# A change to a kernel

A Trainium2 kernel in Tile. Each change is traced through the code before it is run; then its result is given, and at the end why.

## The inputs

From the reference program:

~~~python
D_MODEL = 1024
BATCH = 1
SEQ = 256
DEPTH = 2
N_MIXERS = 4
HEAD_DIM = 64
N_HEADS_GROUP = D_MODEL // (N_MIXERS * HEAD_DIM)
GROUP_WIDTH = N_HEADS_GROUP * HEAD_DIM
MIX_WIDTH = N_MIXERS * GROUP_WIDTH
Q_BLK = 128
GRID_W = 64
NA_ROWS = 8
NA_COLS = 16
DIFF_QK_DIM = HEAD_DIM // 2
DIL_PATTERNS = ((128, 1), (512, 4), (2048, 16))
MLA_Q_RANK = D_MODEL // 4
MLA_KV_RANK = D_MODEL // 8
MLA_NOPE = HEAD_DIM
MLA_ROPE = HEAD_DIM // 2
MLA_V = HEAD_DIM
ROPE_THETA = 10000.0
T5_BUCKETS = 32
T5_MAX_DIST = 1024
T5_HEADS = 2 * N_HEADS_GROUP
D_FF = ((8 * D_MODEL + 3 * 256 - 1) // (3 * 256)) * 256
IN_WIDTH = 9 * GROUP_WIDTH + MLA_Q_RANK + MLA_KV_RANK + MLA_ROPE
EPS = 1e-6
SB_HEADS = D_MODEL // HEAD_DIM
SW_Q_HEADS = D_MODEL // HEAD_DIM
SW_KV_HEADS = max(1, SW_Q_HEADS // 8)
SW_GROUP = SW_Q_HEADS // SW_KV_HEADS
SW_IN = (SW_Q_HEADS + 2 * SW_KV_HEADS) * HEAD_DIM
WINDOW = 128
BLOCK = 128
ROPE_THETA_2 = 500000.0
ROT_DIM = HEAD_DIM // 4
N_MIXERS_2 = 2
def setup_inputs(seed=0):
    out = dict(first_inputs(seed))
    for name, value in second_inputs(seed + 1).items():
        if name != "x":
            out[name + "_2"] = value
    return out
def setup_inputs(seed=0):
    import zlib
    import numpy as np
    out = dict(_drawn_inputs(seed))
    spreads = {}
    factors = {'na_rpb': 3.742,
     'mla_q_norm': 8.0,
     'mla_kv_norm': 5.839,
     'norm_gains_2': 2.668,
     'sw_q_gain_2': 8.0,
     'sw_k_gain_2': 8.0,
     'sw_sinks_2': 125.171}
    for name, (base, spread) in spreads.items():
        noise = np.random.default_rng([zlib.crc32(name.encode()), seed]).standard_normal(out[name].shape)
        drawn = base * np.exp(spread * noise) if base else spread * noise
        out[name] = __import__('jax').numpy.asarray(drawn.astype(out[name].dtype))
    for name, factor in factors.items():
        out[name] = (out[name] * factor).astype(out[name].dtype)
    return out
~~~

## The kernel

This version passes the check below. Parts that the changes do not touch are left out, as marked.

~~~python
import math
from contextlib import ExitStack
import numpy as np
import concourse.bass as bass
import concourse.tile as tile
from concourse import mybir
from concourse._compat import with_exitstack
F32 = mybir.dt.float32
F32R = mybir.dt.float32r
BF16 = mybir.dt.bfloat16
I32 = mybir.dt.int32
AF = mybir.ActivationFunctionType
ALU = mybir.AluOpType
PSUM = bass.MemoryType.PSUM
D = 1024
S = 256
DEPTH = 2
NF = 22
DFF = NF * 128
EPS = 1e-6
NEG = -1e30
STAGES = 99
UNITS_PER_CHUNK = 2
def weight_units():
    units = []
    def add(key, name, idx, k0, nk, c0, nc):
        units.append((key, name, idx, k0, nk, c0, nc))
    def ffn(tag, gate, up, down):
        def dn(f):
            add((tag, "d", f), down[0], down[1], f, 1, 0, D)
# ... lines 31 to 42 left out
    def qkv(tag, name, idx, qc, kc, vc, parts="vqk"):
        for part in parts:
            if part == "v":
                for j in range(2):
                    add((tag, "v", j), name, idx, 4 * j, 4, vc, 256)
            else:
                c = qc if part == "q" else kc
                for j in range(2):
                    add((tag, part, j), name, idx, 0, 8, c + 128 * j, 128)
    for l in range(DEPTH):
        for j in range(4):
            add((("low", l), j), "w_in", (l,), 2 * j, 2, 2304, 416)
        for m, parts in ((1, "v"), (None, ""), (1, "qk"), (0, "vqk"), (2, "vqk")):
            if m is None:
                add((("uq", l), 0), "w_uq", (l,), 0, 2, 0, 384)
                add((("ukv", l), 0), "w_ukv", (l,), 0, 1, 0, 512)
            else:
                b = 768 * m
                qkv(("mix", l, m), "w_in", (l,), b, b + 256, b + 512, parts)
# ... lines 62 to 64 left out
    for i in range(DEPTH):
        n = "ffn_w_gate_up_2"
        ffn(("ffn2", i, 0), (n, (i, 0), 0), (n, (i, 0), DFF), ("ffn_w_down_2", (i, 0)))
        if i == 0:
            for g, parts in ((0, "v"), (1, "v"), (0, "qk"), (1, "qk"), (2, "vqk"), (3, "vqk")):
                qkv(("sb", g), "sb_w_in_2", (0,), 256 * g, D + 256 * g, 2 * D + 256 * g, parts)
            for k in range(8):
                add((("sbo",), k), "sb_w_out_2", (0,), k, 1, 0, D)
        else:
            for g in (4, 0, 1, 2, 3):
                for j in range(2):
# ... lines 76 to 80 left out
C_ID = 0
C_NA = C_ID + 128
C_SW = C_NA + 64
C_NU = C_SW + 384
C_RQ = C_NU + 128
C_RK = C_RQ + 64
C_IF = C_RK + 64
C_END = C_IF + 8
C_SB = C_END
C_LC = C_SB + 384
C_ALL = C_LC + 384
R_QG = 0
R_KG = 64
R_SI = 128
R_LA = 144
R_MQ = R_LA + 256
R_MK = R_MQ + 512
R_SU = R_MK + 256
R_END = R_SU + 128
# ... lines 100 to 127 left out
def t5_buckets():
    rel = np.arange(-255, 256)
    n = np.abs(rel)
    large = 8 + (np.log(np.maximum(n, 1) / 8) / math.log(128) * 8).astype(np.int64)
    return np.where(rel > 0, 16, 0) + np.where(n < 8, n, np.minimum(large, 15))
def two_pi_parts():
    parts, rest = [], 2 * math.pi
    for _ in range(4):
        m, e = math.frexp(rest)
        part = math.ldexp(math.floor(m * 256), e - 8)
        parts.append(part)
        rest -= part
    parts.append(float(np.float32(rest)))
    return parts
@with_exitstack
def kernel_body(ctx: ExitStack, tc: tile.TileContext, x_in, wst, gains, rows, pos, rpb, t5, cst_in, out):
    nc = tc.nc
    PE, ACT, DVE, POOL = nc.tensor, nc.scalar, nc.vector, nc.gpsimd
    pc = ctx.enter_context(tc.tile_pool(name="const", bufs=1))
    wk = ctx.enter_context(tc.tile_pool(name="work", bufs=2))
    pp = ctx.enter_context(tc.tile_pool(name="psum", bufs=4, space=PSUM))
    units = weight_units()
    chunks = []
    at = 0
    slot = []
# ... lines 153 to 161 left out
    raw = {}
    split = {}
    done = {"load": 0, "split": 0}
    held = [False]
    RAW_BUFS, W_BUFS, LIVE = 3, 7, 6
    def load_chunk(c):
        off, n = chunks[c]
        t = wk.tile([128, n], F32, name="raw", tag="raw", bufs=RAW_BUFS)
        nc.sync.dma_start(out=t, in_=wst[off:off + 128 * n].rearrange("(p n) -> p n", p=128))
        raw[c] = t
    def loads_to(c):
        while done["load"] <= min(c, len(chunks) - 1):
            load_chunk(done["load"])
            done["load"] += 1
    def split_piece(n, engine):
        ch, o, w = slot[n]
        loads_to(ch + RAW_BUFS - 1)
        hi = wk.tile([128, w], F32R, name="wh", tag="wh", bufs=W_BUFS)
        lo = wk.tile([128, w], F32R, name="wl", tag="wl", bufs=W_BUFS)
        src = raw[ch][:, o:o + w]
        ACT.activation(out=hi, in_=src, func=AF.Copy)
        engine.tensor_tensor(out=lo, in0=src, in1=hi.bitcast(F32), op=ALU.subtract)
        split[n] = (hi, lo)
        if n + 1 == len(slot) or slot[n + 1][0] != ch:
            del raw[ch]
    def ahead(n, engine=None):
        while done["split"] <= min(n, len(units) - 1):
            split_piece(done["split"], engine or DVE)
            done["split"] += 1
    def unit(key):
        n = index[key]
        ahead(n)
        return split[n]
    def pump(live=None, engine=None):
        while not held[0] and len(split) < (live or LIVE) and done["split"] < len(units):
            ahead(done["split"], engine)
    def free(key):
        del split[index[key]]
        pump()
    cst = pc.tile([128, C_END], F32, name="cst")
    row = pc.tile([128, R_END], F32, name="row")
    x = pc.tile([128, 2, D], F32, name="x")
    hh = pc.tile([128, 2, 8, 128], F32R, name="hh")
    hl = pc.tile([128, 2, 8, 128], F32R, name="hl")
    ident = cst[:, C_ID:C_ID + 128]
    zero = pc.tile([128, 1], F32, name="zero")
    mhalf = pc.tile([128, 8], F32, name="mhalf")
    maskb = pc.tile([128, 384], BF16, name="maskb")
    identb = pc.tile([128, 128], BF16, name="identb")
    bias_d = pc.tile([128, 4, 384], F32, name="bias_d")
    bias_c = pc.tile([128, 4, 384], F32, name="bias_c")
    lam = pc.tile([128, 2], F32, name="lam")
    rope = pc.tile([128, 2, 2, 8], F32, name="rope")
    def small(w, name):
        return wk.tile([128, w], F32, name=name, tag=name, bufs=3)
    def gbank(name):
        return pp.tile([128, 512], F32, name=name, tag="g", bufs=4)
    def dbank(name):
        return pp.tile([128, 512], F32, name=name, tag="d", bufs=4)
    def bc(ap, shape):
        return ap.to_broadcast(shape)
    def rsqrt_guess(v, w, div):
        h, y = small(8, "rh")[:, :w], small(8, "ry")[:, :w]
        POOL.tensor_tensor(out=y, in0=v, in1=mhalf[:, :w], op=ALU.pow)
        DVE.tensor_scalar(out=h, in0=v, scalar1=-0.5, scalar2=None, op0=ALU.mult)
        return y, h, div
    def rsqrt_step(y, h, div, w):
        t, z = small(8, "rt")[:, :w], small(8, "rz")[:, :w]
        f = div ** 0.5
        if w == 1:
            DVE.scalar_tensor_tensor(out=t, in0=y, scalar=h, in1=y, op0=ALU.mult, op1=ALU.mult)
        else:
            DVE.tensor_tensor(out=t, in0=y, in1=y, op=ALU.mult)
            DVE.tensor_tensor(out=t, in0=t, in1=h, op=ALU.mult)
        DVE.tensor_scalar(out=t, in0=t, scalar1=f, scalar2=1.5 * f, op0=ALU.mult, op1=ALU.add)
        DVE.tensor_tensor(out=z, in0=t, in1=y, op=ALU.mult)
        return z
    def rsqrt(v, w, div):
        return rsqrt_step(*rsqrt_guess(v, w, div), w)
    gain_t = {}
    gain_n = [0]
    def gains_to(n):
        while gain_n[0] <= min(n, 10):
            t = wk.tile([128, D], F32, name="gb", tag="gb", bufs=2)
            nc.sync.dma_start(out=t, in_=gains[gain_n[0]:gain_n[0] + 1, :].broadcast_to([128, D]))
            gain_t[gain_n[0]] = t
            gain_n[0] += 1
    def x_rstd(i):
        ss = small(2, "ss")
        for j in range(2):
            jk = wk.tile([128, 512], F32, name="junk", tag="t", bufs=3)
            ACT.activation(out=jk, in_=x[:, i, j * 512:(j + 1) * 512], func=AF.Square, accum_out=ss[:, j:j + 1])
        v = small(1, "sv")
        DVE.tensor_scalar(out=v, in0=ss[:, 0:1], scalar1=ss[:, 1:2], scalar2=EPS * D, op0=ALU.add, op1=ALU.add)
        return rsqrt(v, 1, D)
    xns = {}
    def norm_pre(n, i):
        r = x_rstd(i)
        for j in range(2):
            xn = wk.tile([128, 512], F32, name="xn", tag="p", bufs=3)
            sl = slice(j * 512, (j + 1) * 512)
            DVE.scalar_tensor_tensor(out=xn, in0=x[:, i, sl], scalar=r, in1=gain_t[n][:, sl], op0=ALU.mult, op1=ALU.mult)
            xns[i, j] = xn
        if i == 1:
            del gain_t[n]
            gains_to(n + 2)
    def norm_post(i):
        for j in range(2):
            xn = xns.pop((i, j))
            ps = gbank("tp")
            for k in range(4):
                PE.transpose(ps[:, k * 128:(k + 1) * 128], xn[:, k * 128:(k + 1) * 128], ident)
            hilo(ps, hh[:, i, 4 * j:4 * j + 4, :].rearrange("p k t -> p (k t)"),
                 hl[:, i, 4 * j:4 * j + 4, :].rearrange("p k t -> p (k t)"))
    def finish(i, banks, scale, nxt):
        for j in range(2):
            residual(i, j, banks[i][j], scale)
        if nxt == 4:
# ... lines 280 to 283 left out
            nxt = 5
        if nxt is not None:
            norm_pre(nxt, i)
        else:
            for j in range(2):
                sl = slice(j * 512, (j + 1) * 512)
                nc.sync.dma_start(out=out[0, i * 128:(i + 1) * 128, sl], in_=x[:, i, sl])
    def residual(i, j, ps, scale=None):
        sl = slice(j * 512, (j + 1) * 512)
        if scale is None:
            DVE.tensor_tensor(out=x[:, i, sl], in0=ps, in1=x[:, i, sl], op=ALU.add)
        else:
            DVE.scalar_tensor_tensor(out=x[:, i, sl], in0=ps, scalar=scale, in1=x[:, i, sl], op0=ALU.mult, op1=ALU.add)
    def mm3(ps, lh, ll, rh, rl, first, last):
        PE.matmul(ps, lhsT=lh, rhs=rh, start=first, stop=False)
        PE.matmul(ps, lhsT=ll, rhs=rh, start=False, stop=False)
        PE.matmul(ps, lhsT=lh, rhs=rl, start=False, stop=last)
    def gemm_a(key, ps):
        wh, wl = unit(key)
        for k in range(8):
            sl = slice(k * 128, (k + 1) * 128)
            mm3(ps, wh[:, sl], wl[:, sl], hh[:, :, k, :], hl[:, :, k, :], k == 0, k == 7)
            if k == 3:
                yield
        free(key)
        yield
    def gemm_b(keys, outs, n, nk, tiles=(0, 1)):
        for i in tiles:
            for u, key in enumerate(keys):
                wh, wl = unit(key)
                for kk in range(nk):
                    k = u * nk + kk
                    sl = slice(kk * n, (kk + 1) * n)
                    mm3(outs[i], hh[:, i, k, :], hl[:, i, k, :], wh[:, sl], wl[:, sl], k == 0, k == 7)
                if i == 1:
                    free(key)
                yield
    def rows_product(key, ah, al, banks, i, first=False, last=False, halves=(0, 1)):
        wh, wl = unit(key)
        tk = slice(i * 128, (i + 1) * 128)
        for j in halves:
            sl = slice(j * 512, (j + 1) * 512)
            mm3(banks[i][j], ah[:, tk], al[:, tk], wh[:, sl], wl[:, sl], first, last)
        if i == 1 and 1 in halves:
            free(key)
    SKEW = 5
    def rows_steps(keys, acts, scale, nxt):
        banks = [[dbank("o") for _ in range(2)] for _ in range(2)]
        n = len(keys)
        def ready(c):
            while acts(c) is None:
                yield "wait"
# ... lines 336 to 346 left out
        held[0] = True
# ... lines 348 to 351 left out
        held[0] = False
        pump(W_BUFS, POOL)
        held[0] = True
        for c in range(n - SKEW + 1, n - 2):
            rows_product(keys[c], *acts(c), banks, 1)
            if c == n - SKEW + 1:
                held[0] = False
                pump(W_BUFS, POOL)
                held[0] = True
        rows_product(keys[n - 2], *acts(n - 2), banks, 1, halves=(0,))
        rows_product(keys[n - 1], *acts(n - 1), banks, 1, last=True, halves=(0,))
        if nxt is not None:
            norm_post(0)
        rows_product(keys[n - 2], *acts(n - 2), banks, 1, halves=(1,))
        rows_product(keys[n - 1], *acts(n - 1), banks, 1, last=True, halves=(1,))
        finish(1, banks, scale, nxt)
        held[0] = False
        pump()
    def hilo(src, hi, lo):
        ACT.activation(out=hi, in_=src, func=AF.Copy)
        DVE.tensor_tensor(out=lo, in0=src, in1=hi.bitcast(F32), op=ALU.subtract)
    def act_tiles():
        return (wk.tile([128, 256], F32R, name="ah", tag="ah", bufs=8),
                wk.tile([128, 256], F32R, name="al", tag="al", bufs=8))
    def drain(gen):
        for _ in gen:
            pass
    def ffn(tag, scale, nxt):
        if tag == ("ffn", 0):
            load_hank(1)
        acts = {}
        heads = [gbank("gu") for _ in range(2)]
# ... lines 384 to 390 left out
        for i in range(2):
            sg = wk.tile([128, 256], F32, name="sg", tag="sg", bufs=2)
# ... lines 393 to 397 left out
        def steps(n):
            for _ in range(n):
                next(down, None)
        for f in range(2, NF):
            ps = gbank("gu")
            drain(gemm_a((tag, "g", f), ps[:, 0:256]))
            if f == 2:
                pt = gbank("aT")
                for i in range(2):
                    for g in range(2):
                        PE.transpose(pt[:, g * 256 + i * 128:g * 256 + (i + 1) * 128], sgs[i][:, g * 128:(g + 1) * 128], ident)
                for g in range(2):
                    acts[g] = act_tiles()
                    hilo(pt[:, g * 256:(g + 1) * 256], *acts[g])
            if f == 3:
                steps(2)
            if f == 12 and tag == ("ffn", 0):
                na_bias(1)
            drain(gemm_a((tag, "u", f), ps[:, 256:512]))
            sg = wk.tile([128, 256], F32, name="sg", tag="sg", bufs=2)
            ACT.activation(out=sg, in_=ps[:, 0:256], func=AF.Silu)
            DVE.tensor_tensor(out=sg, in0=ps[:, 256:512], in1=sg, op=ALU.mult)
            acts[f] = act_tiles()
            hilo(sg, *acts[f])
            if 3 <= f < NF - 1:
                steps(2)
                acts.pop(f - 4, None)
        drain(down)
    def pipeline(tasks, fill, rate, lag=1):
        n = len(tasks)
        fill.rate = rate
        for t in range(n + 2 * lag):
            if t < n:
                tasks[t][0]()
            fill()
            if 0 <= t - 2 * lag < n:
                tasks[t - 2 * lag][2]()
            fill()
            if 0 <= t - lag < n:
                tasks[t - lag][1]()
            fill()
    class Filler:
        def __init__(self, gen):
            self.gen = gen
            self.seen = set()
            self.credit = 0.0
            self.rate = 1.0
        def step(self):
            v = next(self.gen, "end")
            if v == "end":
                return None
            if v is not None:
                self.seen.add(v)
            return v != "wait"
        def __call__(self, n=None):
            self.credit = min(self.credit + (self.rate if n is None else n), 3.0)
            while self.credit >= 1.0:
                self.credit -= 1.0
                if not self.step():
                    break
        def until(self, mark):
            while mark not in self.seen:
                assert self.step() is not None, mark
    def softmax_rows(ps, widths, t, mn, p, sm, bias, start=None):
        for b, (sl, bb) in enumerate(zip(widths, bias)):
            DVE.tensor_tensor_reduce(out=t[:, sl], in0=ps[:, sl], in1=bb, scale=-1.0,
                                     scalar=1e30 if start is None else start,
                                     op0=ALU.add, op1=ALU.min, accum_out=mn[:, b:b + 1])
            ACT.activation(out=p[:, sl], in_=t[:, sl], func=AF.Exp, scale=-1.0, bias=mn[:, b:b + 1],
                           accum_out=sm[:, b:b + 1])
    HALVES = (slice(0, 256), slice(256, 512))
    def transposed_p(p, n):
        ps = gbank("pT")
        return ps
    na_t, hanks = {}, {}
    def load_hank(l):
        hanks[l] = []
        for h in range(4):
            t = wk.tile([128, 6, 64], F32, name="hank", tag="qk", bufs=6)
            for rl in range(2):
                nc.sync.dma_start(out=t[rl * 64:(rl + 1) * 64],
                                  in_=bass.AP(rpb.tensor, rpb.offset + ((l * 4 + h) * 15 + 5 - rl) * 127,
                                              [[1, 64], [127, 6], [1, 64]]))
            hanks[l].append(t)
    def na_bias(l):
        na_t[l] = []
        for h in range(4):
            t = wk.tile([128, 6, 64], F32, name="na", tag="na", bufs=4)
            DVE.tensor_tensor(out=t, in0=hanks[l][h][:, :, ::-1],
                              in1=cst[:, C_NA:C_NA + 64].unsqueeze(1).to_broadcast([128, 6, 64]), op=ALU.add)
            na_t[l].append(t)
    def first_attention(l, nxt):
        marks = {}
        vt, qt, kt = {}, {}, {}
        mix = {k: None for k in range(8)}
        def qkv_fill(m, scale):
            ps = dbank("v")
            yield from gemm_b([(("mix", l, m), "v", j) for j in range(2)], [ps[:, 0:256], ps[:, 256:512]], 256, 4)
            t = wk.tile([128, 2, 256], F32, name="v", tag="v", bufs=3)
            ACT.activation(out=t.rearrange("p a b -> p (a b)"), in_=ps, func=AF.Copy)
            vt[m] = t
            for part, store in (("q", qt), ("k", kt)):
                ps = dbank(part)
                for j in range(2):
                    yield from gemm_a((("mix", l, m), part, j), ps[:, j * 256:(j + 1) * 256])
                t = wk.tile([128, 2, 256], F32, name="qk", tag="qk", bufs=6)
                ACT.activation(out=t.rearrange("p a b -> p (a b)"), in_=ps, func=AF.Copy,
                               scale=scale if part == "q" else 1.0)
                store[m] = t
            yield ("qkv", m)
        def out_fill():
            while mix[2] is None:
                yield "wait"
            order = (6, 7, 2, 3, 0, 1, 4, 5)
            yield from rows_steps([(("wo", l), k) for k in order], lambda c: mix[order[c]], None, nxt)
            yield "out"
        def all_fill():
            yield from qkv_fill(1, 32.0 ** -0.5)
            yield from qkv_fill(0, 0.125)
            yield from qkv_fill(2, 0.125)
            yield from out_fill()
        fill = Filler(all_fill())
        lows = [(("low", l), j) for j in range(4)]
        cqh = wk.tile([128, 2, 3, 128], F32R, name="cqh", tag="cqh", bufs=1)
        cql = wk.tile([128, 2, 3, 128], F32R, name="cql", tag="cql", bufs=1)
        kcat, qcat, v3 = [], [], wk.tile([128, 2, 256], F32, name="v", tag="v", bufs=3)
        def low(i):
            ps = dbank("low")
            for u, key in enumerate(lows):
                wh, wl = unit(key)
                for kk in range(2):
                    k = 2 * u + kk
                    sl = slice(kk * 416, (kk + 1) * 416)
                    mm3(ps[:, 0:416], hh[:, i, k, :], hl[:, i, k, :], wh[:, sl], wl[:, sl], k == 0, k == 7)
                if i == 1:
                    free(key)
            ss = small(2, "ss")
            jk = wk.tile([128, 512], F32, name="junk", tag="t", bufs=3)
            ACT.activation(out=jk[:, 0:256], in_=ps[:, 0:256], func=AF.Square, accum_out=ss[:, 0:1])
            ACT.activation(out=jk[:, 256:384], in_=ps[:, 256:384], func=AF.Square, accum_out=ss[:, 1:2])
            v = small(2, "sw")
            DVE.tensor_scalar(out=v[:, 0:1], in0=ss[:, 0:1], scalar1=EPS * 256, scalar2=None, op0=ALU.add)
            DVE.tensor_scalar(out=v[:, 1:2], in0=ss[:, 1:2], scalar1=2.0, scalar2=EPS * 256, op0=ALU.mult, op1=ALU.add)
            r = rsqrt(v, 2, 256)
            c = wk.tile([128, 384], F32, name="cqn", tag="p", bufs=3)
            DVE.scalar_tensor_tensor(out=c[:, 0:256], in0=ps[:, 0:256], scalar=r[:, 0:1],
                                     in1=row[:, R_MQ + 256 * l:R_MQ + 256 * (l + 1)], op0=ALU.mult, op1=ALU.mult)
            DVE.scalar_tensor_tensor(out=c[:, 256:384], in0=ps[:, 256:384], scalar=r[:, 1:2],
                                     in1=row[:, R_MK + 128 * l:R_MK + 128 * (l + 1)], op0=ALU.mult, op1=ALU.mult)
            kc = wk.tile([128, 4, 96], F32, name="kcat", tag="cat", bufs=4)
            t = wk.tile([128, 2, 2, 16], F32, name="rt", tag="rt2", bufs=1)
# ... lines 549 to 552 left out
            def four(ap):
                return ap.unsqueeze(1).to_broadcast([128, 4, 16])
            POOL.tensor_tensor(out=kc[:, :, 64:80], in0=four(t[:, 0, 0, :]), in1=four(t[:, 1, 1, :]), op=ALU.subtract)
            POOL.tensor_tensor(out=kc[:, :, 80:96], in0=four(t[:, 0, 1, :]), in1=four(t[:, 1, 0, :]), op=ALU.add)
            kcat.append(kc)
            return c
        def low_t(i, c):
            ps = gbank("tp")
            for k in range(3):
                PE.transpose(ps[:, k * 128:(k + 1) * 128], c[:, k * 128:(k + 1) * 128], ident)
            hilo(ps[:, 0:384], cqh[:, i].rearrange("p k t -> p (k t)"), cql[:, i].rearrange("p k t -> p (k t)"))
        def up(i):
# ... lines 565 to 576 left out
            qc = wk.tile([128, 4, 96], F32, name="qcat", tag="cat", bufs=4)
            ACT.activation(out=qc[:, :, 0:64], in_=q3[:, :, 0:64], func=AF.Copy, scale=96.0 ** -0.5)
            t = wk.tile([128, 2, 4, 2, 16], F32, name="rtq", tag="rtq", bufs=1)
            for j in range(2):
                cs = cst[:, C_RQ + 32 * i + 16 * j:C_RQ + 32 * i + 16 * j + 16]
                cs = cs.unsqueeze(1).unsqueeze(1).to_broadcast([128, 4, 2, 16])
                DVE.tensor_tensor(out=t[:, j], in0=q3[:, :, 64:96].rearrange("p h (a b) -> p h a b", a=2), in1=cs, op=ALU.mult)
            POOL.tensor_tensor(out=qc[:, :, 64:80], in0=t[:, 0, :, 0, :], in1=t[:, 1, :, 1, :], op=ALU.subtract)
            POOL.tensor_tensor(out=qc[:, :, 80:96], in0=t[:, 0, :, 1, :], in1=t[:, 1, :, 0, :], op=ALU.add)
            k3 = p2.rearrange("p (h d) -> p h d", h=4)
            ACT.activation(out=kcat[i][:, :, 0:64], in_=k3[:, :, 0:64], func=AF.Copy)
            DVE.tensor_copy(out=v3[:, i].rearrange("p (h d) -> p h d", h=4), in_=k3[:, :, 64:128])
            qcat.append(qc)
        def cat_t(cat, store, hp):
            ps = gbank("tp")
            for h in range(2):
                for i in range(2):
                    o = (2 * h + i) * 128
                    PE.transpose(ps[0:96, o:o + 128], cat[i][:, 2 * hp + h, :], ident)
            t = wk.tile([128, 2, 256], F32, name="qk", tag="qk", bufs=6)
            ACT.activation(out=t[0:96].rearrange("p a b -> p (a b)"), in_=ps[0:96, :], func=AF.Copy)
            store[3, hp] = t
        c0 = low(0)
        fill(2)
        norm_post(1)
        pump()
        c1 = low(1)
        low_t(0, c0)
        fill(2)
        up(0)
        low_t(1, c1)
        fill(2)
        up(1)
        if l == 0:
            prepare_more()
        fill(3)
        for hp in range(2):
            cat_t(qcat, qt, hp)
            cat_t(kcat, kt, hp)
            fill(1)
        vt[3] = v3
        state = {}
        def scores(m, h, c=None):
            ps = gbank("s")
            for i in range(2):
                if m == 3:
                    q, k, pr = qt[3, h // 2][:, h % 2], kt[3, h // 2][:, h % 2], slice(0, 96)
                elif c is None:
                    q, k, pr = qt[m][:, h // 2], kt[m][:, h // 2], slice((h % 2) * 64, (h % 2) * 64 + 64)
                else:
                    o = (h % 2) * 64 + 32 * c
                    q, k, pr = qt[m][:, h // 2], kt[m][:, h // 2], slice(o, o + 32)
                PE.matmul(ps[:, i * 256:(i + 1) * 256], lhsT=q[pr, i * 128:(i + 1) * 128], rhs=k[pr, :], start=True, stop=True)
            p = wk.tile([128, 512], F32, name="p", tag="p", bufs=3)
            mn, sm, rc = small(2, "mn"), small(2, "sm"), small(2, "rc")
            if m == 3:
                DVE.tensor_reduce(out=mn, in_=ps.rearrange("p (a b) -> p a b", a=2), axis=mybir.AxisListType.X, op=ALU.max)
                DVE.tensor_scalar(out=mn, in0=mn, scalar1=-1.0, scalar2=None, op0=ALU.mult)
                for i in range(2):
                    ACT.activation(out=p[:, HALVES[i]], in_=ps[:, HALVES[i]], func=AF.Exp, bias=mn[:, i:i + 1],
                                   accum_out=sm[:, i:i + 1])
            else:
                t = wk.tile([128, 512], F32, name="t", tag="t", bufs=3)
                if m == 0:
                    ps4 = ps.rearrange("p (i a b) -> p i a b", i=2, a=4)
                    bias = [na_t[l][h][:, 2 - 2 * i:6 - 2 * i].rearrange("p a b -> p (a b)") for i in range(2)]
                else:
                    bt = bias_d if m == 1 else bias_c
                    bias = [bt[:, h, 128 - 128 * i:384 - 128 * i] for i in range(2)]
                softmax_rows(ps, HALVES, t, mn, p, sm, bias)
            DVE.reciprocal(out=rc, in_=sm)
            return p, rc
        def transposes(p, name):
            ps = gbank(name)
            for kk in range(2):
                for i in range(2):
                    o = (kk * 2 + i) * 128
                    PE.transpose(ps[:, o:o + 128], p[:, i * 256 + kk * 128:i * 256 + kk * 128 + 128], ident)
            pt = wk.tile([128, 512], F32, name="pt", tag="pt", bufs=2)
            ACT.activation(out=pt, in_=ps, func=AF.Copy)
            return pt
        def plain_head(m, h):
            base = {3: 6, 0: 0, 2: 4}[m]
            def s1():
                if m != 3:
                    fill.until(("qkv", m))
                p, rc = scores(m, h)
                for i in range(2):
                    DVE.tensor_scalar(out=p[:, HALVES[i]], in0=p[:, HALVES[i]], scalar1=rc[:, i:i + 1], scalar2=None, op0=ALU.mult)
                state[m, h] = p
            def s2():
                state[m, h] = transposes(state[m, h], "pT")
            def s3():
                pt = state.pop((m, h))
                if h % 2 == 0:
                    state[m, "o"] = gbank("o")
                ps = state[m, "o"]
                o = (h % 2) * 64
                for kk in range(2):
                    PE.matmul(ps[o:o + 64, 0:256], lhsT=vt[m][:, kk, h * 64:(h + 1) * 64], rhs=pt[:, kk * 256:(kk + 1) * 256],
                              start=kk == 0, stop=kk == 1)
                if h % 2 == 1:
                    a = act_tiles()
                    hilo(ps[:, 0:256], *a)
                    mix[base + h // 2] = a
            return s1, s2, s3
        def diff_head(h):
            def s1():
                fill.until(("qkv", 1))
                p0, r0 = scores(1, h, 0)
                for i in range(2):
                    DVE.tensor_scalar(out=p0[:, HALVES[i]], in0=p0[:, HALVES[i]], scalar1=r0[:, i:i + 1], scalar2=None, op0=ALU.mult)
                fill()
                p1, r1 = scores(1, h, 1)
                DVE.tensor_scalar(out=r1, in0=r1, scalar1=lam[:, l:l + 1], scalar2=-1.0, op0=ALU.mult, op1=ALU.mult)
                for i in range(2):
                    DVE.scalar_tensor_tensor(out=p0[:, HALVES[i]], in0=p1[:, HALVES[i]], scalar=r1[:, i:i + 1],
                                             in1=p0[:, HALVES[i]], op0=ALU.mult, op1=ALU.add)
                state[1, h] = p0
            def s2():
                state[1, h] = transposes(state[1, h], "pT")
            def s3():
                pt = state.pop((1, h))
                if h == 0:
                    state[1, "o"] = dbank("o1")
                ps = state[1, "o"]
                for i in range(2):
                    for kk in range(2):
                        PE.matmul(ps[:, i * 256 + h * 64:i * 256 + (h + 1) * 64],
                                  lhsT=pt[:, (kk * 2 + i) * 128:(kk * 2 + i + 1) * 128],
                                  rhs=vt[1][:, kk, h * 64:(h + 1) * 64], start=kk == 0, stop=kk == 1)
                if h == 3:
                    sq = wk.tile([128, 512], F32, name="sq", tag="t", bufs=3)
                    ACT.activation(out=sq, in_=ps, func=AF.Square)
                    ss = small(8, "ss8")
                    DVE.tensor_reduce(out=ss, in_=sq.rearrange("p (a d) -> p a d", d=64), axis=mybir.AxisListType.X, op=ALU.add)
                    DVE.tensor_scalar(out=ss, in0=ss, scalar1=EPS * 64, scalar2=None, op0=ALU.add)
                    r = rsqrt(ss, 8, 64)
                    on = wk.tile([128, 512], F32, name="on", tag="p", bufs=3)
                    on3 = on.rearrange("p (a d) -> p a d", d=64)
                    DVE.tensor_tensor(out=on3, in0=ps.rearrange("p (a d) -> p a d", d=64),
                                      in1=r.unsqueeze(2).to_broadcast([128, 8, 64]), op=ALU.mult)
                    POOL.tensor_tensor(out=on3, in0=on3, in1=row[:, R_SU + 64 * l:R_SU + 64 * (l + 1)].unsqueeze(1).to_broadcast([128, 8, 64]),
                                       op=ALU.mult)
                    state[1, "on"] = on
            return s1, s2, s3
        def diff_out():
            on = state.pop((1, "on"))
            ps = gbank("oT")
            for j in range(2):
                for i in range(2):
                    PE.transpose(ps[:, (j * 2 + i) * 128:(j * 2 + i + 1) * 128], on[:, i * 256 + j * 128:i * 256 + j * 128 + 128], ident)
            for j in range(2):
                a = act_tiles()
                hilo(ps[:, j * 256:(j + 1) * 256], *a)
                mix[2 + j] = a
        def nothing():
            pass
# ... lines 735 to 738 left out
        def s3b():
            s3()
            diff_out()
# ... lines 742 to 745 left out
    def stick(nxt):
# ... lines 747 to 749 left out
        def values(groups):
            ps = {g: dbank("v") for g in groups}
            for i in range(2):
                for g in groups:
                    yield from gemm_b([(("sb", g), "v", j) for j in range(2)], {i: ps[g][:, 256 * i:256 * i + 256]}, 256, 4, (i,))
                yield f"tile{i}"
            for g in groups:
                t = wk.tile([128, 2, 256], F32, name="v", tag="v", bufs=3)
                ACT.activation(out=t.rearrange("p a b -> p (a b)"), in_=ps[g], func=AF.Copy)
                vt[g] = t
        def group(g):
            if g not in vt:
                yield from values((g,))
            for part, store in (("q", qt), ("k", kt)):
                ps = dbank(part)
                for j in range(2):
                    yield from gemm_a((("sb", g), part, j), ps[:, j * 256:(j + 1) * 256])
                t = wk.tile([128, 2, 256], F32, name="qk", tag="qk", bufs=6)
                ACT.activation(out=t.rearrange("p a b -> p (a b)"), in_=ps, func=AF.Copy,
                               scale=0.125 if part == "q" else 1.0)
                store[g] = t
            yield ("qkv", g)
        def out_fill():
            yield from rows_steps([(("sbo",), k) for k in range(8)], lambda c: mix[c], None, nxt)
            yield "out"
        def all_fill():
            yield from values((0, 1))
            for g in range(4):
                yield from group(g)
            yield from out_fill()
# ... lines 780 to 784 left out
        def head(n):
# ... lines 786 to 788 left out
            def s1():
                fill.until(("qkv", g))
                q, k = qt[g][:, h // 2], kt[g][:, h // 2]
                ps = gbank("z")
                PE.matmul(ps[:, 0:384], lhsT=identb, rhs=maskb, start=True, stop=False)
                PE.matmul(ps[:, 0:256], lhsT=k[pr, 0:128], rhs=q[pr, :], start=False, stop=False)
                PE.matmul(ps[:, 256:384], lhsT=k[pr, 128:256], rhs=q[pr, 128:256], start=False, stop=True)
                a = wk.tile([128, 384], F32, name="az", tag="t", bufs=3)
                ACT.activation(out=a, in_=ps[:, 0:384], func=AF.Abs)
                ACT.activation(out=a, in_=a, func=AF.Exp, scale=-1.0)
                ACT.activation(out=a, in_=a, func=AF.Ln, bias=1.0)
                sp = wk.tile([128, 384], F32, name="sp", tag="p", bufs=3)
                DVE.scalar_tensor_tensor(out=sp, in0=ps[:, 0:384], scalar=0.0, in1=a, op0=ALU.max, op1=ALU.add)
                state[n] = (ps, sp)
            def s2():
                ps, sp = state[n]
                nu, no = cst[:, C_NU:C_NU + 128], cst[:, C_NU:C_NU + 1].to_broadcast([128, 128])
                PE.matmul(ps[:, 0:256], lhsT=nu, rhs=sp[:, 0:256], start=False, stop=False, skip_group_check=True)
                PE.matmul(ps[:, 128:256], lhsT=no, rhs=sp[:, 256:384], start=False, stop=False, skip_group_check=True)
                PE.matmul(ps[:, 256:384], lhsT=nu, rhs=sp[:, 256:384], start=False, stop=True, skip_group_check=True)
                w = wk.tile([128, 384], F32, name="w", tag="pt", bufs=2)
                ACT.activation(out=w, in_=ps[:, 0:384], func=AF.Exp)
                state[n] = w
            def s3():
                w = state.pop(n)
                if h % 2 == 0:
                    state["o"] = gbank("o")
                ps = state["o"]
                PE.matmul(ps[pr, 0:256], lhsT=vt[g][:, 0, h * 64:(h + 1) * 64], rhs=w[:, 0:256], start=True, stop=False)
                PE.matmul(ps[pr, 128:256], lhsT=vt[g][:, 1, h * 64:(h + 1) * 64], rhs=w[:, 256:384], start=False, stop=True)
                if h % 2 == 1:
                    a = act_tiles()
                    hilo(ps[:, 0:256], *a)
                    mix[n // 2] = a
# ... lines 823 to 825 left out
    def window(nxt):
# ... lines 827 to 830 left out
        def squares(ps, heads):
            n = 2 * heads
            sq = wk.tile([128, 2, heads, 64], F32, name="sq", tag="t", bufs=3)
            ACT.activation(out=sq, in_=ps, func=AF.Square)
            ss = small(8, "ss8")[:, 0:n]
            DVE.tensor_reduce(out=ss, in_=sq.rearrange("p i h d -> p (i h) d"), axis=mybir.AxisListType.X, op=ALU.add)
            DVE.tensor_scalar(out=ss, in0=ss, scalar1=EPS * 64, scalar2=None, op0=ALU.add)
            return rsqrt_guess(ss, n, 64)
        def normed(ps, heads, gcol, guess):
            n = 2 * heads
            r = rsqrt_step(*guess, n)
            y = wk.tile([128, 2, heads, 64], F32, name="qn", tag="p", bufs=3)
            for i in range(2):
                DVE.tensor_tensor(out=y[:, i], in0=ps[:, i], in1=r[:, i * heads:(i + 1) * heads].unsqueeze(2).to_broadcast([128, heads, 64]), op=ALU.mult)
            y3 = y.rearrange("p i h d -> p (i h) d")
            POOL.tensor_tensor(out=y3, in0=y3, in1=row[:, gcol:gcol + 64].unsqueeze(1).to_broadcast([128, n, 64]), op=ALU.mult)
            for i in range(2):
                y16 = y[:, i, :, 0:16].rearrange("p h (a b) -> p h a b", a=2)
                t = wk.tile([128, 2, heads, 2, 8], F32, name="rts", tag="rtq", bufs=1)
                for j in range(2):
                    POOL.tensor_tensor(out=t[:, j], in0=y16, in1=rope[:, i, j].unsqueeze(1).unsqueeze(1).to_broadcast([128, heads, 2, 8]), op=ALU.mult)
                POOL.tensor_tensor(out=y[:, i, :, 0:8], in0=t[:, 0, :, 0, :], in1=t[:, 1, :, 1, :], op=ALU.subtract)
                POOL.tensor_tensor(out=y[:, i, :, 8:16], in0=t[:, 0, :, 1, :], in1=t[:, 1, :, 0, :], op=ALU.add)
            return y
        def transposed(y):
            ps = gbank("tp")
            for j in range(2):
                for i in range(2):
                    PE.transpose(ps[:, (j * 2 + i) * 128:(j * 2 + i + 1) * 128],
                                 y[:, i, 2 * j:2 * j + 2, :].rearrange("p h d -> p (h d)"), ident)
            t = wk.tile([128, 2, 256], F32, name="qk", tag="qk", bufs=6)
            ACT.activation(out=t.rearrange("p a b -> p (a b)"), in_=ps, func=AF.Copy)
            return t
        def kv_done(ps, guess):
            ps3 = ps.rearrange("p (i c) -> p i c", i=2)
            y = normed(ps3[:, :, 0:128].rearrange("p i (h d) -> p i h d", h=2), 2, R_KG, guess)
            k4 = wk.tile([128, 2, 4, 64], F32, name="k4", tag="p", bufs=3)
            POOL.tensor_copy(out=k4.rearrange("p i (h c) d -> p (i h) c d", c=2),
                             in_=y.rearrange("p i h d -> p (i h) d").unsqueeze(2).to_broadcast([128, 4, 2, 64]))
            kT.append(k4)
        def in_fill():
            pend = None
            for g in (4, 0, 1, 2, 3):
                ps = dbank("qkv")
                keys = [(("sw", g), j) for j in range(2)]
                for n, _ in enumerate(gemm_b(keys, [ps[:, 0:256], ps[:, 256:512]], 256, 4)):
                    if n == 1 and pend is not None:
                        pend()
                        pend = None
                        yield ("q", g - 1)
                    elif n == 1 and g == 4:
                        yield "tile0"
                    else:
                        yield
                ps3 = ps.rearrange("p (i c) -> p i c", i=2)
                if g == 4:
                    v = wk.tile([128, 2, 128], F32, name="v", tag="v", bufs=3)
# ... lines 888 to 890 left out
                    pend = lambda ps=ps, guess=guess: kv_done(ps, guess)
                else:
                    ps4 = ps.rearrange("p (i h d) -> p i h d", i=2, h=4)
                    guess = squares(ps4, 4)
                    def pend(g=g, ps4=ps4, guess=guess):
                        qn[g] = normed(ps4, 4, R_QG, guess)
# ... lines 897 to 900 left out
        def all_fill():
            yield from in_fill()
            yield
            yield from rows_steps([(("swo",), k) for k in range(8)], lambda c: mix[c], None, nxt)
            yield "out"
        def q_ready(g):
            if g < 4 and g not in qT:
                fill.until(("q", g))
                qT[g] = transposed(qn.pop(g))
        fill = Filler(all_fill())
        fill.until("tile0")
        norm_post(1)
        pump()
        fill.until(("q", 1))
        kT[0] = transposed(kT[0])
        q_ready(0)
        state = {}
        WID = (slice(0, 256), slice(256, 384))
        def head(n):
            g, h = divmod(n, 4)
            o = (h % 2) * 64
            pr = slice(o, o + 64)
            kv = n // 8
            def s1():
                q_ready(g)
                q, k = qT[g][:, h // 2], kT[0][:, kv]
                ps = gbank("s")
                PE.matmul(ps[:, 0:256], lhsT=q[pr, 128:256], rhs=k[pr, :], start=True, stop=True)
                PE.matmul(ps[:, 256:384], lhsT=q[pr, 0:128], rhs=k[pr, 0:128], start=True, stop=True)
                t = wk.tile([128, 384], F32, name="t", tag="t", bufs=3)
                p = wk.tile([128, 384], F32, name="p", tag="p", bufs=3)
                mn, sm, rc, es = small(2, "mn"), small(2, "sm"), small(2, "rc"), small(2, "es")
                softmax_rows(ps, WID, t, mn, p, sm, [cst[:, C_SW:C_SW + 256], cst[:, C_SW + 256:C_SW + 384]],
                             start=nsink[:, n:n + 1])
                ACT.activation(out=es, in_=mn, func=AF.Exp, bias=row[:, R_SI + n:R_SI + n + 1])
                DVE.tensor_tensor(out=sm, in0=sm, in1=es, op=ALU.add)
                DVE.reciprocal(out=rc, in_=sm)
                for b in range(2):
                    DVE.tensor_scalar(out=p[:, WID[b]], in0=p[:, WID[b]], scalar1=rc[:, b:b + 1], scalar2=None, op0=ALU.mult)
                state[n] = p
                if h == 3:
                    q_ready(g + 1)
            def s2():
                p = state[n]
                ps = gbank("pT")
                for c, src in enumerate((256, 0, 128)):
                    PE.transpose(ps[:, c * 128:(c + 1) * 128], p[:, src:src + 128], ident)
                pt = wk.tile([128, 384], F32, name="pt", tag="pt", bufs=2)
                ACT.activation(out=pt, in_=ps[:, 0:384], func=AF.Copy)
                state[n] = pt
            def s3():
                pt = state.pop(n)
                if h % 2 == 0:
                    state["o"] = gbank("o")
                ps = state["o"]
                v = vv[0]
                PE.matmul(ps[pr, 0:256], lhsT=v[:, 0, kv * 64:kv * 64 + 64], rhs=pt[:, 0:256], start=True, stop=False)
                PE.matmul(ps[pr, 128:256], lhsT=v[:, 1, kv * 64:kv * 64 + 64], rhs=pt[:, 256:384], start=False, stop=True)
                if h % 2 == 1:
                    a = act_tiles()
                    hilo(ps[:, 0:256], *a)
                    mix[n // 2] = a
            return s1, s2, s3
        pipeline([head(n) for n in range(16)], fill, 0.4, 2)
        fill.until("out")
    nsink = pc.tile([128, 16], F32, name="nsink")
    def load_t5():
        tiles = []
        for h in range(8):
            t = wk.tile([128, 384], F32, name="hank", tag="qk", bufs=6)
            nc.sync.dma_start(out=t, in_=bass.AP(t5.tensor, t5.offset + h * 511, [[1, 128], [1, 384]]))
            tiles.append(t)
        return tiles
    def prepare():
        DVE.memset(mhalf, -0.5)
        DVE.memset(zero, 0.0)
        nc.sync.dma_start(out=x[:, 0], in_=x_in[0, 0:128, :])
        gains_to(0)
        nc.sync.dma_start(out=cst, in_=cst_in[:, 0:C_END])
        loads_to(0)
        nc.sync.dma_start(out=x[:, 1], in_=x_in[0, 128:256, :])
        loads_to(2)
        norm_pre(0, 0)
        ahead(1)
        norm_post(0)
        norm_pre(0, 1)
        ahead(5)
        nc.sync.dma_start(out=row, in_=rows.broadcast_to([128, R_END]))
        load_hank(0)
    def prepare_more():
        na_bias(0)
        tiles = load_t5()
        pi = pc.tile([128, 2], I32, name="pi")
        nc.sync.dma_start(out=pi, in_=pos)
        extra = []
        for c in (C_LC, C_SB):
            t = wk.tile([128, 384], F32, name="extra", tag="t", bufs=3)
            nc.sync.dma_start(out=t, in_=cst_in[:, c:c + 384])
            extra.append(t)
        for h in range(4):
            DVE.tensor_tensor(out=bias_d[:, h], in0=tiles[h][:, ::-1], in1=zero.to_broadcast([128, 384]), op=ALU.add)
        for h in range(4):
            DVE.tensor_tensor(out=bias_c[:, h], in0=tiles[4 + h][:, ::-1], in1=extra[0], op=ALU.add)
        DVE.tensor_copy(out=maskb, in_=extra[1])
        DVE.tensor_copy(out=identb, in_=ident)
        DVE.tensor_scalar(out=nsink, in0=row[:, R_SI:R_SI + 16], scalar1=-1.0, scalar2=None, op0=ALU.mult)
        DVE.tensor_scalar(out=row[:, R_QG:R_QG + 64], in0=row[:, R_QG:R_QG + 64], scalar1=0.125, scalar2=None, op0=ALU.mult)
        for l in range(DEPTH):
            li = 0.8 - 0.6 * math.exp(-0.3 * l)
            v = row[:, R_LA + 128 * l:R_LA + 128 * (l + 1)].rearrange("p (a b d) -> p a b d", a=2, b=2)
            pr = pc.tile([128, 2, 32], F32, name=f"lp{l}")
            DVE.tensor_tensor(out=pr, in0=v[:, :, 0, :], in1=v[:, :, 1, :], op=ALU.mult)
            s2 = pc.tile([128, 2], F32, name=f"ls{l}")
            DVE.tensor_reduce(out=s2, in_=pr, axis=mybir.AxisListType.X, op=ALU.add)
            ACT.activation(out=s2, in_=s2, func=AF.Exp)
            DVE.tensor_tensor(out=lam[:, l:l + 1], in0=s2[:, 0:1], in1=s2[:, 1:2], op=ALU.subtract)
            DVE.tensor_scalar(out=lam[:, l:l + 1], in0=lam[:, l:l + 1], scalar1=li, scalar2=None, op0=ALU.add)
            sl = slice(R_SU + 64 * l, R_SU + 64 * (l + 1))
            DVE.tensor_scalar(out=row[:, sl], in0=row[:, sl], scalar1=1.0 - li, scalar2=None, op0=ALU.mult)
        pf = pc.tile([128, 2], F32, name="pf")
        DVE.tensor_copy(out=pf, in_=pi)
        ang = pc.tile([128, 2, 8], F32, name="ang")
        m = pc.tile([128, 2, 8], F32, name="angm")
        for i in range(2):
            DVE.tensor_scalar(out=ang[:, i], in0=cst[:, C_IF:C_IF + 8], scalar1=pf[:, i:i + 1], scalar2=None, op0=ALU.mult)
        magic = 1.5 * 2.0 ** 23
        for j, shift in ((0, 0.25), (1, 0.0)):
            DVE.tensor_scalar(out=m, in0=ang, scalar1=1.0 / (2 * math.pi), scalar2=shift, op0=ALU.mult, op1=ALU.add)
            DVE.tensor_scalar(out=m, in0=m, scalar1=magic, scalar2=None, op0=ALU.add)
            DVE.tensor_scalar(out=m, in0=m, scalar1=-magic, scalar2=-shift, op0=ALU.add, op1=ALU.add)
            a = pc.tile([128, 2, 8], F32, name=f"red{j}")
            for n, part in enumerate(two_pi_parts()):
                DVE.scalar_tensor_tensor(out=a, in0=m, scalar=-part, in1=ang if n == 0 else a, op0=ALU.mult, op1=ALU.add)
            pi32 = float(np.nextafter(np.float32(math.pi), np.float32(0)))
            DVE.tensor_scalar(out=a, in0=a, scalar1=pi32, scalar2=-pi32, op0=ALU.min, op1=ALU.max)
            ACT.activation(out=rope[:, :, j], in_=a, func=AF.Sin)
    with tc.manual_schedule():
        prepare()
        stages = []
        for l in range(DEPTH):
            stages.append((first_attention, (l,), 2 * l + 1))
            stages.append((ffn, (("ffn", l), None), 2 * l + 2))
        stages.append((ffn, (("ffn2", 0, 0), 0.5), 6))
        stages.append((stick, (), 7))
        stages.append((ffn, (("ffn2", 0, 1), 0.5), 8))
        stages.append((ffn, (("ffn2", 1, 0), 0.5), 9))
        stages.append((window, (), 10))
        stages.append((ffn, (("ffn2", 1, 1), 0.5), None))
        for n, (f, args, nxt) in enumerate(stages[:STAGES]):
            f(*args, nxt if n + 1 < min(STAGES, len(stages)) else None)
def layout(inputs):
    a = {k: np.asarray(v) for k, v in inputs.items()}
    parts = []
    us = weight_units()
    for c0 in range(0, len(us), UNITS_PER_CHUNK):
        cols = []
        for _, name, idx, k0, nk, c, n in us[c0:c0 + UNITS_PER_CHUNK]:
            w = a[name][idx][k0 * 128:(k0 + nk) * 128, c:c + n]
            cols.append(w.reshape(nk, 128, n).transpose(1, 0, 2).reshape(128, nk * n))
        parts.append(np.concatenate(cols, axis=1).reshape(-1))
    gains = np.concatenate([
        a["attn_norm"][0:1], a["ffn_norm"][0:1], a["attn_norm"][1:2], a["ffn_norm"][1:2],
        a["final_norm"].reshape(1, D), a["norm_gains_2"].reshape(6, D)])
    rows = np.concatenate([a[k].reshape(-1) for k in (
        "sw_q_gain_2", "sw_k_gain_2", "sw_sinks_2", "diff_lambda", "mla_q_norm", "mla_kv_norm", "diff_subln")])
    return {
        "x": a["x"],
        "w": np.concatenate(parts),
        "gains": gains,
        "rows": rows.reshape(1, R_END),
        "pos": np.ascontiguousarray(a["positions_2"].reshape(2, 128).T),
# ... lines 1072 to 1075 left out
_OUTS = [((1, S, D), "float32")]
def kernel(**inputs):
# ... lines 1078 to 1083 left out
    for name, v in layout(inputs).items():
        arrays[f"in_{name}_dram"] = v
        args.append(nc.dram_tensor(f"in_{name}_dram", v.shape, _mybir.dt.from_np(v.dtype), kind="ExternalInput").ap())
    for i, (shape, dtype) in enumerate(_OUTS):
        dt = _mybir.dt.from_np(np.dtype(dtype))
        args.append(nc.dram_tensor(f"out_{i}_dram", shape, dt, kind="ExternalOutput").ap())
# ... lines 1090 to 1094 left out
~~~

## The check

Each version is built for the chip and then run in the instruction-level simulator with its race detector on. The run must end, and the outputs must be finite and agree with the reference within bounds. A version can fail by a data race, a semaphore race, a deadlock, NaN or inf, wrong values, a read of memory that it has not written, or a refusal by the build. The simulator fills memory that was never written with NaN and refuses most reads of bytes that still belong to an earlier tile. Tile gives a tile its slot at its first write; tiles of one tag take their slots in the order in which the code first writes them, while other ready work may be reordered; a deadlock over slots is found when the kernel is built.

## Change 1, to the kernel above

~~~diff
--- before.py
+++ after.py
@@ -473,9 +473,9 @@
     def load_hank(l):
         hanks[l] = []
         for h in range(4):
-            t = wk.tile([128, 6, 64], F32, name="hank", tag="qk", bufs=6)
+            t = wk.tile([128, 6, 64], F32, name="hank", tag="cat", bufs=4)
             for rl in range(2):
-                nc.sync.dma_start(out=t[rl * 64:(rl + 1) * 64],
+                POOL.dma_start(out=t[rl * 64:(rl + 1) * 64],
                                   in_=bass.AP(rpb.tensor, rpb.offset + ((l * 4 + h) * 15 + 5 - rl) * 127,
                                               [[1, 64], [127, 6], [1, 64]]))
             hanks[l].append(t)
@@ -660,6 +660,8 @@
             def s1():
                 if m != 3:
                     fill.until(("qkv", m))
+                if m == 0 and l not in na_t:
+                    na_bias(l)
                 p, rc = scores(m, h)
                 for i in range(2):
                     DVE.tensor_scalar(out=p[:, HALVES[i]], in0=p[:, HALVES[i]], scalar1=rc[:, i:i + 1], scalar2=None, op0=ALU.mult)
@@ -967,10 +969,13 @@
     def load_t5():
         tiles = []
         for h in range(8):
-            t = wk.tile([128, 384], F32, name="hank", tag="qk", bufs=6)
+            tag, bufs = ("qk", 6) if h < 6 else ("pt", 2)
+            t = wk.tile([128, 384], F32, name="hank", tag=tag, bufs=bufs)
             nc.sync.dma_start(out=t, in_=bass.AP(t5.tensor, t5.offset + h * 511, [[1, 128], [1, 384]]))
             tiles.append(t)
         return tiles
+    tiles, extra = [], []
+    pi = pc.tile([128, 2], I32, name="pi")
     def prepare():
         DVE.memset(mhalf, -0.5)
         DVE.memset(zero, 0.0)
@@ -986,22 +991,19 @@
         norm_pre(0, 1)
         ahead(5)
         nc.sync.dma_start(out=row, in_=rows.broadcast_to([128, R_END]))
-        load_hank(0)
-    def prepare_more():
-        na_bias(0)
-        tiles = load_t5()
-        pi = pc.tile([128, 2], I32, name="pi")
+        tiles.extend(load_t5())
         nc.sync.dma_start(out=pi, in_=pos)
-        extra = []
         for c in (C_LC, C_SB):
-            t = wk.tile([128, 384], F32, name="extra", tag="t", bufs=3)
+            t = wk.tile([128, 384], F32, name="extra", tag="na", bufs=4)
             nc.sync.dma_start(out=t, in_=cst_in[:, c:c + 384])
             extra.append(t)
+    def prepare_more():
         for h in range(4):
             DVE.tensor_tensor(out=bias_d[:, h], in0=tiles[h][:, ::-1], in1=zero.to_broadcast([128, 384]), op=ALU.add)
         for h in range(4):
             DVE.tensor_tensor(out=bias_c[:, h], in0=tiles[4 + h][:, ::-1], in1=extra[0], op=ALU.add)
         DVE.tensor_copy(out=maskb, in_=extra[1])
+        load_hank(0)
         DVE.tensor_copy(out=identb, in_=ident)
         DVE.tensor_scalar(out=nsink, in0=row[:, R_SI:R_SI + 16], scalar1=-1.0, scalar2=None, op0=ALU.mult)
         DVE.tensor_scalar(out=row[:, R_QG:R_QG + 64], in0=row[:, R_QG:R_QG + 64], scalar1=0.125, scalar2=None, op0=ALU.mult)
~~~

### Trace

1. Hunks in order.
   - `load_hank`: four tiles of [128, 6, 64] F32 move from tag "qk" (6 slots) to "cat" (4 slots). Their eight DMAs move from the sync queue to POOL.
   - `plain_head.s1`: for m == 0, `na_bias(l)` runs if `l not in na_t`.
   - `load_t5`: tiles 0 to 5 stay in "qk", while 6 and 7 go to "pt" (2 slots).
   - `tiles`, `extra` and `pi` are created in the enclosing body.
   - `prepare`/`prepare_more`: the t5, `pi` and `extra` loads move into `prepare`. `extra` goes from "t" to "na" (4 slots). `na_bias(0)` leaves `prepare_more`, and `load_hank(0)` moves after the `maskb` copy.

2. Sizes. A hank tile is 6*64*4 = 1536 bytes per partition, and `kcat`/`qcat` are 4*96*4 = 1536. The t5 tile is 1536 bytes against 2048 for `pt` and for "qk" ([128, 2, 256]). `extra` is 1536, equal to an `na` tile. No slot count or maximum grows, and `pi` is the same 8 bytes, so the space total does not rise.

3. Names. `prepare` calls `tiles.extend(load_t5())` and `extra.append(t)`, which mutate the outer lists. `prepare_more` no longer assigns `tiles`, `extra` or `pi`, so its reads reach the outer objects. Does anything read them before they are filled? `prepare()` is the first call under `tc.manual_schedule()`, and `prepare_more()` runs inside `first_attention` at l == 0. `tiles` then holds 8 entries and `extra` holds 2. `pf` copies `pi` after `nc.sync.dma_start(out=pi, in_=pos)` has been traced, and Tile adds that wait.

4. Early loads on the sync queue. Tiles 0..5 take the six "qk" slots, 6 and 7 take the two "pt" slots, and the two extras take "na" slots. All are first users of their tags, so none of these DMAs waits for a slot. They stand behind the raw loads requested by `ahead(5)`. With 2 units per chunk, unit 5 is in chunk 2, so chunk 4 is the furthest load. It needs the slot of chunk 1, whose units 2 and 3 were split earlier. That needs nothing queued behind it.

5. Does any other "qk" writer arrive before `prepare_more` reads the t5 tiles? Such a writer would wait on DVE reads that come later. `first_attention` calls `fill(2)` three times before `prepare_more`, so six generator steps run. In `qkv_fill(1)`, `gemm_b` with two keys and two tiles yields four times. Steps 5 and 6 are the two yields of `gemm_a` for q, j = 0. The "qk" tile for q is written only after j = 1 yields twice more, at step 9. `fill(3)` after `prepare_more` makes steps 7, 8 and 9. The first new "qk" write therefore follows the `bias_d`/`bias_c` reads in code order; ACT waits for DVE, and those reads wait only for sync DMAs. Closed.

6. "qk" trips afterwards: q of m = 1, then k of m = 1, and the four `cat_t` tiles make six at most before any is consumed. The t5 tiles are gone by then, so the count is six of six, and the next pair comes from `qkv_fill(0)` as older ones are used up. The hanks no longer sit in this ring, so it is not tighter than it was.

7. "pt": tiles 6 and 7 are read by `bias_c[:, 2]` and `bias_c[:, 3]`. The next "pt" writer is `transposes`, run from the heads after `prepare_more`. It waits on finished DVE work.

8. "cat" at l = 0, the dangerous change. The four slots are filled in order by `kcat[0]` in `low(0)`, `kcat[1]` in `low(1)`, `qcat[0]` in `up(0)` and `qcat[1]` in `up(1)`. `load_hank(0)` then wants all four again, while their readers, the `PE.transpose` calls of `cat_t`, are traced later. The first hank DMA therefore stalls the POOL queue until those transposes finish. Does anything the transposes need stand behind it on POOL?
   - The POOL writes to `kc` and `qc` are traced before `load_hank(0)`.
   - The rest of `prepare_more` is DVE and ACT only; it holds no `rsqrt` and hence no POOL pow.
   - `fill(3)` and the two `fill(1)` calls reach only `qkv_fill(1)`. Their `free` calls `pump()` with engine None, so splitting uses DVE; the POOL form occurs in `rows_steps`, reached much later.
   - `cat_t` uses PE, a "tp" bank and an ACT copy into "qk".
   No required POOL instruction is behind the DMA, so PE proceeds and the slots free.

9. Does DVE wait for a hank before the transposes? In the old position `na_bias(0)` inside `prepare_more` would have done so, and with "cat" it would close a cycle. That call is removed; the only reader now is `na_bias(l)` in `s1` of m = 0, called from the head pipeline after both `cat_t` passes. DVE then waits on POOL DMAs, which wait on transposes that precede it. The chain is acyclic.

10. Is the slot overwritten safely? Tile makes the hank DMA wait for the PE reads of the old tile, and each hank is filled in two halves, `rl*64` to `rl*64+64`, covering all 128 partitions. `na_bias` reads all of it after both DMAs. The Trainium skill's DMA page says the landed data is guaranteed by the full completion count, not by queue order; Tile issues that wait for a POOL DMA too.

11. Is the transfer legal from POOL? Source and destination are F32 with no transpose or cast, and the last dim is contiguous with 256-byte runs; 64*6 = 384 runs per DMA. The skill's DMA page allows plain DMAs from GpSimd. The DRAM pattern is unchanged, so indices are the same.

12. "na": the extras hold two slots. `na_bias(0)` writes two free slots, then the two extras' slots, after `bias_c` and `maskb` have read them. `scores(0, h)` reads `na_t[l]` right after `s1` has built it, and it is called for m = 0 only from there. The first m = 0 head builds all four tiles; later heads find `l in na_t`.

13. Second layer. `ffn` with tag ("ffn", 0) calls `load_hank(1)`: the "cat" slots were read by `na_bias(0)` in attention 0. At f == 12, `na_bias(1)` reads them and rewrites the "na" slots after attention 0's `scores`. `kcat` of layer 1 follows that read. In `s1`, 1 is in `na_t`, so nothing is repeated.

14. Hidden lines: the exact head order (735 to 738) and parts of `low` are left out. Step 9 needs only that the heads follow `cat_t`, and step 12 holds for any order.

15. Weighing: every moved load has its writer before its first read, and every reused slot has its readers earlier or independent of the waiting queue. The riskiest new access is the hank DMA into "cat" from POOL. It is closed by `PE.transpose(ps[0:96, o:o + 128], cat[i][:, 2 * hp + h, :], ident)` needing only POOL work issued before it, together with the later `na_bias`. The forecast is a pass, with the remaining doubt on builder behaviour over the stalled POOL queue.

Verdict before the run: it passes the check (chance of passing: 88 in 100).

### Result

The version passed the check.

## Why change 1 passed

A near version deadlocked:

~~~text
DeadlockException: Deadlock detected!
Tile qk_618 (needed by I-619, InstActivation from kernel.py::597) is waiting for a slot of tag 'qk' (without tag= or offset=, a tile's tag is its name) of pool 'work' (bufs=6); all of that tag's slots are held by hank_504, hank_507, hank_510, hank_513, qk_591, qk_611.
Tile raw_771 (needed by I-772, InstDMACopy from kernel.py::170) is waiting for a slot of tag 'raw' (without tag= or offset=, a tile's tag is its name) of pool 'work' (bufs=3); all of that tag's slots are held by raw_459, raw_480, raw_632.
If the tiles on a line above must be live at the same time, raise bufs= for their tag or give some of them another tag.
[cut]
~~~

From that version to this one:

~~~diff
--- before.py
+++ after.py
@@ -474,5 +474,5 @@
         hanks[l] = []
         for h in range(4):
-            t = wk.tile([128, 6, 64], F32, name="hank", tag="qk", bufs=6)
+            t = wk.tile([128, 6, 64], F32, name="hank", tag="cat", bufs=4)
             for rl in range(2):
                 POOL.dma_start(out=t[rl * 64:(rl + 1) * 64],
~~~

The place that could most easily have broken is where the hanks wait. `load_hank(0)` now runs inside `prepare_more`, but the tiles are read only by `na_bias(l)` in `s1` of the m = 0 heads. In between, `cat_t` writes four "qk" tiles and the filler's step 9, within `fill(3)`, writes the q tile of m = 1.

In the near version the hanks are in "qk". The message lists four `hank` tiles plus `qk_591` and `qk_611` as the holders of all six slots. By code order these two are likely the q tile and the first `cat_t` tile. `qk_618` then waits at the `cat_t` activation. The hanks are released only by `na_bias`, which stands later in the code, after `fill.until(("qkv", 0))` and after filler steps whose weight splits use ACT after the waiting copy and then DVE. The `raw_771` wait is likely a consequence.

`tag="cat", bufs=4` keeps the passing version right. Its hanks take the slots of `kcat` and `qcat`, whose last readers are the `PE.transpose` calls in `cat_t`. Those need only POOL work issued before the hank DMAs. "qk" then has room for q, four `cat_t` tiles and k: six.

The deciding rule comes from the message and the check's text: a tile needs a free slot of its tag, and tiles of one tag are first written in code order; with it goes `tc.manual_schedule()`, under which each engine issues its instructions in the order written, so `na_bias` cannot be reordered ahead of the work that waits. In the original kernel, `na_bias(0)` at the head of `prepare_more` freed the hanks' "qk" slots before `cat_t` ran.

On a chip. No chip run of this version is shown, and a pass in the simulator leaves that open.

The trace in hindsight. The forecast was right. Steps 6, 8 and 9 decided it: the "qk" count, the POOL queue behind the hank DMAs, and the moved `na_bias`.

Step 6 is false in its order: "q of m = 1, then k of m = 1, and the four `cat_t` tiles". The q tile comes at filler step 9, the four `cat_t` tiles follow with step 10 between the second and the third and step 11 after the fourth, and k comes at step 13. The total of six stands.

Step 9's remark that the old position with "cat" "would close a cycle" is a guess, not run. Step 9 needs only that the heads follow `cat_t`, as step 14 says; the printed code defines them after it, and the order among them is left out. The pass settles the doubt over the stalled POOL queue for the build and simulator.

To carry over. When a load is moved earlier than its reader or given another tag, list every tile of that tag first written between the load and the reader's release, and check that the release does not stand behind one of them that finds no free slot; where the load itself waits for a slot, check as in step 8 that the readers it waits for need nothing behind the load.
